# A change to a kernel

A Trainium2 kernel in raw Bass. Each change is traced through the code before it is run; then its result is given, and at the end why.

## The inputs

From the reference program:

~~~python
D_MODEL = 1024
BATCH = 1
SEQ = 512
DEPTH = 1
DEC_BATCH = 8
DEC_SEQ = 1
PAST_LEN = 4096
PAGE_SIZE = 128
HEAD_DIM = 64
N_HEADS_TOTAL = D_MODEL // HEAD_DIM
N_ATT_HEADS = N_HEADS_TOTAL // 2
N_RWKV_HEADS = N_HEADS_TOTAL - N_ATT_HEADS
ATT_WIDTH = N_ATT_HEADS * HEAD_DIM
RWKV_WIDTH = N_RWKV_HEADS * HEAD_DIM
DIL_PATTERNS = ((128, 1), (512, 4), (2048, 16))
MAX_WIN = max(w for w, _ in DIL_PATTERNS)
Q_BLOCK = 128
DECAY_LORA = max(32, int(round(1.8 * D_MODEL ** 0.5 / 32.0)) * 32)
AAA_LORA = max(32, int(round(1.8 * D_MODEL ** 0.5 / 32.0)) * 32)
GATE_LORA = max(32, int(round(0.6 * D_MODEL ** 0.8 / 32.0)) * 32)
D_FF = 256 * int(round(8 * D_MODEL / 3 / 256))
CONV_W = 3
LN_EPS = 1e-5
GN_EPS = 64e-5
ALPHA = (2.0 * DEPTH) ** 0.25
BETA = (8.0 * DEPTH) ** -0.25
RW_SPLITS = (RWKV_WIDTH, 2 * RWKV_WIDTH, 3 * RWKV_WIDTH, 3 * RWKV_WIDTH + DECAY_LORA, 3 * RWKV_WIDTH + DECAY_LORA + AAA_LORA)
IN_COLS = 3 * ATT_WIDTH + RW_COLS
~~~

The reference program's inputs, by name, type and shape:

~~~text
x_prompt: float32 [1, 512, 1024]
x_sample: float32 [8, 1, 1024]
cache_k_win: float32 [1, 8, 2048, 8, 64]
cache_v_win: float32 [1, 8, 2048, 8, 64]
state_shift: float32 [1, 8, 1024]
state_wkv: float32 [1, 8, 8, 64, 64]
state_conv: float32 [1, 8, 2, 2816]
w_in: float32 [1, 1024, 3360]
mu_shift: float32 [1, 1824]
w0: float32 [1, 512]
w_lora_up: float32 [1, 64, 512]
a0: float32 [1, 512]
a_lora_up: float32 [1, 64, 512]
g_lora_up: float32 [1, 160, 512]
k_k: float32 [1, 512]
k_a: float32 [1, 512]
r_k: float32 [1, 8, 64]
gn_w: float32 [1, 512]
gn_b: float32 [1, 512]
w_out: float32 [1, 1024, 1024]
ln1_g: float32 [1, 1024]
ln1_b: float32 [1, 1024]
w_ffn_in: float32 [1, 1024, 5632]
conv_w: float32 [1, 3, 2816]
conv_b: float32 [1, 2816]
w_ffn_out: float32 [1, 2816, 1024]
ln2_g: float32 [1, 1024]
ln2_b: float32 [1, 1024]
~~~

## The kernel

This version passes the check below. Parts that the changes do not touch are left out, as marked.

~~~python
import math
from contextlib import ExitStack
import numpy as np
import concourse.bass as bass
from concourse import mybir
F32 = mybir.dt.float32
F32R = mybir.dt.float32r
ALU = mybir.AluOpType
ACT = mybir.ActivationFunctionType
AX = mybir.AxisListType.X
P = 128
D = 1024
T = 512
B = 8
HD = 64
H = 8
AW = H * HD
KT = D // P
FF = 2816
FT = FF // P
GL = 160
PAST = 2048
TB = T // P
# ... lines 24 to 26 left out
TC = T + B
TH = TC // 2
# ... lines 29 to 59 left out
Q = TH // 4
# ... lines 61 to 64 left out
NSB = 3
# ... lines 66 to 72 left out
CH = 64
NCH = T // CH
NLEV = 6
# ... lines 76 to 82 left out
C_GB = C_GW + CC
C_L1G = C_GB + CC
C_L1B = C_L1G + KT
C_L2G = C_L1B + KT
C_L2B = C_L2G + KT
C_CW = C_L2B + KT
C_CB = C_CW + 3 * FT
C_EPS = C_CB + FT
C_QUAD = C_EPS + 2
# ... lines 92 to 94 left out
def shape_constants():
# ... lines 96 to 106 left out
    lev = np.zeros((P, NLEV + 1, CH), np.float32)
    for l in range(NLEV):
        row, at = k[:, None] >> l, t[None, :] >> l
        if l == 0:
# ... lines 111 to 118 stand in the diff
    slope = 2.0 ** -np.arange(1, H + 1)
    c["abias"] = np.where(n > 0, np.log(np.maximum(n, 1)) - slope[:, None, None] * dist, NEG).astype(np.float32)
    far = np.full((NSB, P), -1)
# ... lines 122 to 127 left out
    c["sbias"] = np.tile(sb.reshape(H, NSB * P), (B, 1)).astype(np.float32)
    r = i - 40 * (i // 32)
    c["own_head"] = ((r[:, None] == np.arange(AW)[None, :] // HD) & (r[:, None] < H)).astype(np.float32)
# ... lines 131 to 136 left out
def layer(nc, a):
    perm = ExitStack()
    def sem(name):
        return perm.enter_context(nc.semaphore(name))
# ... lines 141 to 144 left out
    banks = perm.enter_context(nc.psum_tensor("banks", [P, 8, 512], F32))
# ... lines 146 to 169 left out
    def col(k):
        return par[:, k:k + 1]
    mixer = ExitStack()
    centre = sb(mixer, "centre", [P, P])
    level = sb(mixer, "level", [P, NLEV + 1, CH])
# ... lines 175 to 222 left out
    sprob = sb(pb2, "sprob", [P, NSB, B * H])
# ... lines 224 to 232 left out
    lower = sb(pb2, "lower", [P, H, 2, CH])
    xx = sb(pb2, "xx", [P, H, 2, CH])
# ... lines 235 to 264 left out
    x1_hi = sb(pc, "x1_hi", [P, KT, TC], F32R)
# ... lines 266 to 273 left out
    lst = sb(pc, "lst", [P, 6, Q])
# ... lines 275 to 327 left out
    s_pback = sem("s_pback")
    s_prob = sem("s_prob")
# ... lines 330 to 369 left out
    x0_done = sem("x0_done")
    p_ps = sem("p_ps")
# ... lines 372 to 377 stand in the diff
    wu_done = sem("wu_done")
    mr_ps = sem("mr_ps")
# ... lines 380 to 409 left out
    ln_mb = sem("ln_mb")
    ln_c = sem("ln_c")
# ... lines 412 to 418 stand in the diff
    gp_ready = sem("gp_ready")
    tail_done = sem("tail_done")
# ... lines 421 to 429 left out
        def own(signal):
            count[signal.name] = count.get(signal.name, 0) + 1
            engine.wait_ge(signal, count[signal.name])
# ... lines 433 to 444 left out
    def span(half):
        return slice(half * TH, (half + 1) * TH)
# ... lines 447 to 457 left out
    def _(sp):
# ... lines 459 to 467 left out
        def bias(h):
            if h >= 2:
                sp.wait_ge(a_biased, H * (h // 2))
# ... lines 471 to 507 left out
        for half in range(2):
# ... lines 509 to 601 left out
        for l in range(L_FF, N_LATE):
            weights(N_IN + l)
        sp.wait_ge(tail_done, FT)
# ... lines 605 to 611 stand in the diff
    def _(pool):
        own = settled(pool)
        def w_low(l):
# ... lines 615 to 617 left out
            pool.tensor_tensor(lo[:, 0:n * P], w_raw[:, s % 2, 0:n * P], hi[:, 0:n * P].bitcast(F32), ALU.subtract)\
# ... lines 619 to 623 left out
        for r in range(NKV):
            pool.memset(kv[96:P, r * NSB * AW:(r + 1) * NSB * AW], 0.0).then_inc(zeroed, 1)
            own(zeroed)
        def products(b):
# ... lines 628 to 630 left out
            rows = kv[:, r * NSB * AW:(r + 1) * NSB * AW].rearrange("p (t n) -> p t n", t=NSB)
            pool.tensor_tensor(rows, rows, qs[:, b % 2, :].unsqueeze(1).broadcast_to([P, NSB, AW]), ALU.mult)\
                .then_inc(q_used, 1)
            own(q_used)
            x = kv[:, r * NSB * AW:(r + 1) * NSB * AW].rearrange("p (g d) -> p g d", d=HD)
            pool.tensor_tensor(x[:, :, 0:HD // 2], x[:, :, 0:HD // 2], x[:, :, HD // 2:HD], ALU.add).then_inc(s_prod, 1)
# ... lines 637 to 654 left out
        step(swk, swk, swt[:, :, :], ALU.subtract)
        step(swt[:, :, :], vals(sval[:, :]), keys(2), ALU.mult)
        step(swk, swk, swt[:, :, :], ALU.add)
        step(swt[:, :, :], swk, keys(0), ALU.mult)
        def gate_parts(u):
# ... lines 660 to 667 left out
            own(gn_g)
            pool.tensor_tensor(unit(gw_gate[:, u % 2, 1, :], u), unit(gsb, u), unit_of(rw[:, J_V:J_V + CC, :], u), ALU.mult)\
                .then_inc(gn_g, 1)
# ... lines 671 to 677 stand in the diff
            own(ln_lo_odd)
        pool.wait_ge(y_landed, 32)
        w_low(0)
# ... lines 681 to 702 left out
    def _(ac):
        own = settled(ac)
        def w_high(s):
# ... lines 706 to 708 left out
            ac.activation(w_hi[:, s % 2, :], w_raw[:, s % 2, :], ACT.Copy).then_inc(w_hi_ready, 1)
            own(w_hi_ready)
        def late_high(l):
# ... lines 712 to 728 left out
            ac.activation(w_at(l)[0][:, 0:n * P], w_raw[:, s % 2, 0:n * P], ACT.Copy).then_inc(w_hi_ready, 1)
# ... lines 730 to 733 left out
        for half in range(2):
            for q in range(KT // 2):
                x, t = slice(half * XH, (half + 1) * XH), slice(2 * q, 2 * q + 2)
                ac.wait_ge(x_landed[4 * half + q], 16)
                ac.activation(x_hi[:, t, x], att[:, t, x], ACT.Copy).then_inc(x_hi_ready, 1)
                own(x_hi_ready)
        def evac(s, half):
# ... lines 741 to 757 left out
            ac.activation(out, banks[:, (2 * s + half) % 3, 0:XH], ACT.Copy).then_inc(in_copied, 1)
# ... lines 759 to 764 left out
        def att_exp(u):
# ... lines 766 to 769 left out
            ac.activation(x, x, ACT.Exp, bias=nmax[:, u:u + 1], accum_out=rsum[:, u:u + 1]).then_inc(a_exp, 1)
            own(a_exp)
        def pt_copy(u):
# ... lines 773 to 777 left out
            ac.activation(pt[:, u % 2, 0:n], banks[:, 4 - u % 2, 0:n], ACT.Copy).then_inc(a_pt, 1)
            own(a_pt)
        def att_mix(c):
            ac.wait_ge(a_pv, TB * (c + 1))
            ac.activation(mixa_hi[:, c, 0:T], banks[:, 5, :], ACT.Copy).then_inc(a_mix_hi, 1)
            own(a_mix_hi)
        def low_sigmoid(c):
            ac.wait_ge(lora_ps, c + 1)
            for dst, bias, b in ((yy, C_W0, 6), (aa, C_A0, 3)):
                ac.activation(dst[:, c, :].rearrange("p (a b) -> p a b", a=2), banks[:, b:b + 2, 0:XH], ACT.Sigmoid,
                              bias=col(bias + c)).then_inc(lora_out, 1)
# ... lines 789 to 795 left out
        def decays(c):
# ... lines 797 to 801 left out
            for i, sign in enumerate((-DEC, DEC)):
                ac.activation(edec[:, i, :, :], cum[:, c, :, :], ACT.Exp, scale=sign).then_inc(edec_done, 1)
                own(edec_done)
        for s in range(N_IN + 1):
# ... lines 806 to 821 left out
            if s == 7:
                ac.wait_ge(kk_cl, 1)
                ac.activation(knorm[:, :], knorm[:, :], ACT.Sqrt).then_inc(n_root, 1)
# ... lines 825 to 838 left out
        def rows_copy(i):
            ac.wait_ge(s_rows_ps, i + 1)
            ac.activation(srow[0:B, i * AW:(i + 1) * AW], banks[0:B, 7, :], ACT.Copy).then_inc(s_rows, 1)
            own(s_rows)
        def vt_copy(tb):
            ac.wait_ge(vt_ps, tb + 1)
            ac.activation(vt[:, tb, :], banks[:, 6, :], ACT.Copy).then_inc(vt_done, 1)
            own(vt_done)
        def x0_copy(n, g):
            ac.wait_ge(x0_ps, 2 * n + g + 1)
            ac.activation(xx[:, 4 * g:4 * g + 4, :, :].rearrange("p h a s -> p a h s"),
# ... lines 850 to 855 stand in the diff
                .then_inc(b1_done, 1)
            own(b1_done)
        def wu_copy(n):
            for g, b in enumerate((3, 6)):
                ac.wait_ge(wu_ps, 2 * n + g + 1)
                ac.activation(nwu[:, 4 * g:4 * g + 4, :], banks[:, b, :].rearrange("p (h v) -> p h v", h=4),
                              ACT.Copy, scale=-1.0).then_inc(wu_done, 1)
                own(wu_done)
        def ny_copy(n):
            ac.wait_ge(ny_ps, n + 1)
            for j, b in enumerate((6, 2)):
                for c in range(CC):
                    x = slice(c * HD, (c + 1) * HD)
                    ins = ac.activation(nv[:, j, x], banks[:, b, x], ACT.Copy, scale=dec[:, c, 2 * n + j:2 * n + j + 1])
                ins.then_inc(nv_done, 1)
                own(nv_done)
            for j, b in enumerate((6, 2)):
                q = 2 * n + j
                ac.activation(yy[:, :, q * CH:(q + 1) * CH],
                              banks[:, b, 256:512].rearrange("p (c t) -> p c t", c=CC), ACT.Copy)\
                    .then_inc(y0_done, 1)
                own(y0_done)
        def token_copy(n, i):
            ac.wait_ge(bt_ps, 3 * n + i + 1)
            if i >= 1:
                ac.activation((atok if i == 2 else ktok)[:, :], banks[:, 6, :], ACT.Copy).then_inc(bt_done, 1)
            else:
                ac.activation(rhs2[:, :, 0:HD], banks[:, 6, :].rearrange("p (h k) -> p h k", h=H), ACT.Copy)\
# ... lines 884 to 886 left out
        ac.activation(gath[:, :, 1, :], gath[:, :, 1, :], ACT.Exp, scale=-DEC).then_inc(ga_exp, 1)
        own(ga_exp)
        ac.wait_ge(ends_in, 2 * CC)
        ac.activation(dec[:, :, :], dec[:, :, :], ACT.Exp, scale=DEC).then_inc(ends_done, 1)
# ... lines 891 to 897 left out
        vt_copy(0)
        rows_copy(2)
# ... lines 900 to 916 stand in the diff
                        ac.activation(rw[:, J_V + c, :], rw[:, J_V + c, :], ACT.Identity, bias=col(C_GB + c))\
# ... lines 918 to 928 stand in the diff
                    own(lo_act)
                    late_high(0)
# ... lines 931 to 940 left out
        def gate_copy(u):
# ... lines 942 to 945 left out
            ac.activation(gsb[:, 0:w], banks[:, 5, 0:w], ACT.Copy).then_inc(gn_gs, 1)
# ... lines 947 to 954 left out
        def gn_root(u):
# ... lines 956 to 959 left out
            ac.activation(gsd[:, 0:w], banks[:, 5, 0:w], ACT.Sqrt, bias=col(C_EPS + 1)).then_inc(n_root, 1)
            own(n_root)
        def gn_high(u):
            ac.wait_ge(gn_o, u + 1)
            ac.activation(mixed(mixb_hi, u), unit(gyc, u), ACT.Copy).then_inc(gn_hi, 1)
# ... lines 965 to 979 left out
        ac.activation(yy[:, :, T + 1:XC:2], banks[:, 7, CC * B:2 * CC * B].rearrange("p (c b) -> p c b", c=CC), ACT.Copy)\
# ... lines 981 to 1003 left out
        def ln_square(half, i):
# ... lines 1005 to 1008 left out
            ac.activation(lsq[:, i % 2, :, :], z[:, 2 * i:2 * i + 2, span(half)], ACT.Square).then_inc(n_sq, 1)
            own(n_sq)
        def ln_root(half):
            ac.wait_ge(n_sum, SQ_L + KT // 2 * (half + 1))
# ... lines 1013 to 1026 stand in the diff
                ln_square(half, i)
                if half == 0 and i in (1, 3):
# ... lines 1029 to 1037 stand in the diff
        for f in range(FT):
            i = 2 * f
            ac.wait_ge(late_used, i + 1)
# ... lines 1041 to 1043 left out
            ac.activation(gp[:, f % 2, 2:2 + TC].rearrange("p (a b) -> p a b", a=2), pair_of(i)[:, :, 0:TH], ACT.Copy)\
# ... lines 1045 to 1056 left out
            ac.activation(h_hi[:, f, :], hh[:, :], ACT.Copy).then_inc(h_hi_ready, 1)
# ... lines 1058 to 1064 left out
        def l2_last(half):
            ac.wait_ge(z_ready, (Z_2 + KT - 1) + half + 1)
            ac.activation(zsq[:, KT - 1, half, :], z[:, KT - 1, span(half)], ACT.Square).then_inc(n_sq, 1)
            own(n_sq)
        def l2_root(half):
            ac.wait_ge(l2_var, half + 1)
# ... lines 1071 to 1087 stand in the diff
            l2_shift(1, c)
    @block.vector
    def _(ve):
        own = settled(ve)
# ... lines 1092 to 1096 left out
        def tt(out, a0, a1, op):
            return ve.tensor_tensor(out, a0, a1, op)
        def stt(out, a0, s, a1, op0, op1):
            return ve.scalar_tensor_tensor(out, a0, s, a1, op0, op1)
        def w_low(s):
            ve.wait_ge(w_hi_ready, s + 1)
            tt(w_lo[:, s % 2, :], w_raw[:, s % 2, :], w_hi[:, s % 2, :].bitcast(F32), ALU.subtract).then_inc(w_lo_ready, 1)
            own(w_lo_ready)
        w_low(0)
        for half in range(2):
            for q in range(KT // 2):
                x, t = slice(half * XH, (half + 1) * XH), slice(2 * q, 2 * q + 2)
                ve.wait_ge(x_hi_ready, 4 * half + q + 1)
                tt(x_lo[:, t, x], att[:, t, x], x_hi[:, t, x].bitcast(F32), ALU.subtract).then_inc(x_lo_ready, 1)
# ... lines 1111 to 1114 left out
        def shift(s):
# ... lines 1116 to 1120 left out
            link(tt(out, prev, cur, ALU.subtract))
            stt(out, out, col(C_MU + j), cur, ALU.mult, ALU.add).then_inc(rw_ready, 1)
            own(rw_ready)
        def soft(u):
# ... lines 1125 to 1131 left out
            stt(x, banks[:, 6 + u % 2, 0:n], HD ** -0.5, abias[:, h % 2, T - n:T], ALU.mult, ALU.add).then_inc(a_biased, 1)
# ... lines 1133 to 1135 left out
        def scale(u):
# ... lines 1137 to 1141 left out
        def mix_lo(c):
            ve.wait_ge(a_mix_hi, c + 1)
            tt(mixa_lo[:, c, 0:T], banks[:, 5, :], mixa_hi[:, c, 0:T].bitcast(F32), ALU.subtract).then_inc(a_mix_lo, 1)
            own(a_mix_lo)
        def key_in(c):
            ve.tensor_scalar(rw[:, J_KK + c, :], rw[:, J_K + c, :], col(C_KK + c), None, ALU.mult).then_inc(kk_in, 1)
            own(kk_in)
        def decay_sums(c):
# ... lines 1150 to 1155 left out
            tt(x, x, refs[:, c, :].unsqueeze(2).broadcast_to([P, NCH, CH + 1]), ALU.subtract).then_inc(ends_in, 1)
# ... lines 1157 to 1160 left out
        def key_norm(c):
# ... lines 1162 to 1165 left out
            tt(kk2, kk2, banks[:, b:b + 2, 0:XH], ALU.mult).then_inc(kk_ap, 1)
# ... lines 1167 to 1170 left out
        def transform(c):
            link(stt(yy[:, c, :], rw[:, J_R + c, :], col(C_RK + c), rw[:, J_K + c, :], ALU.mult, ALU.mult))
            ve.wait_ge(edec_done, 2 * c + 2)
            for x, e in ((rw[:, J_KK + c, 0:T], edec[:, 0, :, 0:CH]), (rw[:, J_R + c, 0:T], edec[:, 0, :, 1:CH + 1]),
                         (aa[:, c, 0:T], edec[:, 1, :, 1:CH + 1]), (rw[:, J_K + c, 0:T], edec[:, 1, :, 1:CH + 1])):
                x = x.rearrange("p (n t) -> p n t", t=CH)
                tt(x, x, e, ALU.mult).then_inc(qb_done, 1)
                own(qb_done)
        for s in range(N_IN + 1):
# ... lines 1180 to 1208 left out
            if 0 <= k < TICKS:
                for p in range(2):
                    soft(2 * k + p)
                for p in range(2):
                    scale(2 * k + p)
            if s in S_SHAPE:
                transform(S_SHAPE.index(s))
        eye = level[:, NLEV, :]
        def inverse_start(n, g):
            ve.wait_ge(sc_ps, 2 * n + g + 1)
            hs = slice(4 * g, 4 * g + 4)
            tt(lower[:, hs, :, :].rearrange("p (c b) a s -> p b c (a s)", b=2),
# ... lines 1221 to 1224 left out
        def key_masks(n):
            ve.wait_ge(pc_ps, 3 * n + 1)
            for p in range(2):
                tt(ms[:, n % 2, p::2, CH:3 * CH], banks[:, post_bank(n, p), :].rearrange("p (c s) -> p c s", c=CC),
                   causal[:, 0:2 * CH].unsqueeze(1).broadcast_to([P, CC, 2 * CH]), ALU.mult).then_inc(sc_done, 1)
                own(sc_done)
        def value_mask(n, p):
            ve.wait_ge(pc_ps, 3 * n + p + 2)
            tt(ms[:, n % 2, p::2, 0:CH], banks[:, value_bank(n, p), 0:256].rearrange("p (c s) -> p c s", c=CC),
               causal[:, CH:2 * CH].unsqueeze(1).broadcast_to([P, CC, CH]), ALU.mult).then_inc(sc_done, 1)
            own(sc_done)
        def halves(n, l):
            for g in range(2):
                k = (NLEV - 1) * 2 * n + 2 * (l - 1) + g
                hs = slice(4 * g, 4 * g + 4)
                ve.wait_ge(p_ps, k + 1)
                tt(lower[:, hs, 1, :], banks[:, 4 * g, 0:256].rearrange("p (h s) -> p h s", h=4),
                   level[:, l, :].unsqueeze(1).broadcast_to([P, 4, CH]), ALU.mult).then_inc(p_done, 1)
                own(p_done)
        def update(n, l, g):
            k = (NLEV - 1) * 2 * n + 2 * (l - 1) + g
# ... lines 1246 to 1257 stand in the diff
            for j, b in enumerate((2, 3)):
                q = 2 * n + j
                tt(mt[:, j, :].rearrange("p (c k) -> p c k", c=CC),
                   banks[:, b, 0:256].rearrange("p (c k) -> p c k", c=CC),
                   eye.unsqueeze(1).broadcast_to([P, CC, CH]), ALU.add).then_inc(mr_done, 1)
                own(mr_done)
                r = rw[:, J_R:J_R + CC, q * CH:(q + 1) * CH]
                tt(r, r, banks[:, b, 256:512].rearrange("p (c t) -> p c t", c=CC), ALU.add).then_inc(mr_done, 1)
                own(mr_done)
        def chain_state(q):
# ... lines 1268 to 1270 left out
            else:
                ve.wait_ge(ch_ps, q)
                for c in range(CC):
                    x = slice(c * HD, (c + 1) * HD)
                    ins = stt(st[:, q + 1, x], banks[:, 3, x], dec[:, c, q:q + 1], nv[:, q % 2, x], ALU.mult, ALU.add)
            ins.then_inc(st_done, 1)
            own(st_done)
        def add_y(n):
# ... lines 1279 to 1282 left out
            tt(y, y, banks[:, 2, :].rearrange("p (c t) -> p c t", c=CC)[:, :, skip:P], ALU.add).then_inc(yi_done, 1)
            own(yi_done)
        def bonus(c):
# ... lines 1286 to 1289 left out
            tt(v, banks[:, b:b + 2, 0:XH], v, ALU.mult).then_inc(bo_done, 1)
            own(bo_done)
        def s_score(b):
            r = b % NKV
            ve.wait_ge(s_prod, b + 1)
            ve.tensor_reduce(sscore[:, :, b * H:(b + 1) * H],
                             kv[:, r * NSB * AW:(r + 1) * NSB * AW].rearrange("p (t h d) -> p t h d", t=NSB, d=HD)
                             [:, :, :, 0:HD // 2],
                             AX, ALU.add).then_inc(s_red, 1)
# ... lines 1299 to 1310 left out
        def own_heads(g):
            ve.wait_ge(bsel_landed, 32)
            ve.wait_ge(s_pv, NSB * (g + 1))
            tt(sown[:, g, :], banks[:, 7, :], low_up[:, :], ALU.mult).then_inc(s_own, 1)
            own(s_own)
        def state_sum(i):
# ... lines 1317 to 1320 left out
            ve.tensor_reduce(ssa[:, i, :], swt[:, :, :], AX, ALU.add).then_inc(sw_y if i else sw_sa, 1)
# ... lines 1322 to 1382 left out
        def rwkv_sum(half, m):
            ve.wait_ge(o_ps, (Z_A, Z_B)[half] + m + 1)
            tt(z[:, m, span(half)], z[:, m, span(half)], banks[:, 2 * (m % 2), 0:TH], ALU.add).then_inc(z_ready, 1)
            own(z_ready)
        def gn_gted(u):
            ve.wait_ge(n_sq, SQ_G + u + 1)
            ve.wait_ge(gn_g, 2 * u + 1)
            tt(unit(gyc, u), unit(banks[:, 4, :], u), unit(gw_gate[:, u % 2, 0, :], u), ALU.mult).then_inc(gn_ya, 1)
# ... lines 1391 to 1398 left out
        def gn_out(u):
# ... lines 1400 to 1402 left out
            tt(unit(gyc, u), unit(gyc, u), unit(gw_gate[:, u % 2, 1, :], u), ALU.add).then_inc(gn_o, 1)
            own(gn_o)
        def gn_low(u):
            ve.wait_ge(gn_hi, u + 1)
            tt(mixed(mixb_lo, u), unit(gyc, u), mixed(mixb_hi, u).bitcast(F32), ALU.subtract).then_inc(gn_lo, 1)
# ... lines 1408 to 1421 left out
        tt(mixa_lo[:, :, T:TC], banks[:, 7, 0:CC * B].rearrange("p (c b) -> p c b", c=CC),
           mixa_hi[:, :, T:TC].bitcast(F32), ALU.subtract).then_inc(s_mix_lo, 1)
# ... lines 1424 to 1445 left out
        rwkv_sum(0, 0)
        gn_out(3)
        rwkv_sum(0, 1)
        gn_low(3)
        gn_gted(4)
        rwkv_sum(0, 2)
        gn_recip(4)
        rwkv_sum(0, 3)
        gn_out(4)
        gn_low(4)
        for m in range(4, KT):
            rwkv_sum(0, m)
        def ln_mean(half):
# ... lines 1459 to 1461 left out
            ve.tensor_scalar(lst[:, 0, :], banks[:, (3, 7)[half], 0:Q], 1.0 / D, None, ALU.mult)\
                .then_inc(ln_m, 1)
            own(ln_m)
        def across(b):
            return banks[:, b, 0:TH].unsqueeze(1).broadcast_to([P, 2, TH])
        def ln_centre(half, i):
            ve.wait_ge(ln_mb, half + 1)
            x = z[:, 2 * i:2 * i + 2, span(half)]
            tt(x, x, across(1), ALU.subtract).then_inc(ln_c, 1)
            own(ln_c)
        def ln_recip(half):
            ve.wait_ge(n_root, RT_L + half + 1)
            if half:
# ... lines 1475 to 1495 stand in the diff
            own(ln_lo_even)
        ln_mean(0)
# ... lines 1498 to 1504 left out
        rwkv_sum(1, 0)
        ln_centre(0, 3)
        rwkv_sum(1, 1)
# ... lines 1508 to 1537 stand in the diff
            base = T + 2 + B
            g = gp[:, f % 2, :]
            ve.wait_ge(gp_ready, f + 1)
# ... lines 1541 to 1548 left out
            link(ve.tensor_scalar(cv[:, 0:n], g[:, 2:GW], col(C_CW + 2 * FT + f), col(C_CB + f), ALU.mult, ALU.add))
            link(stt(cv[:, 0:n], g[:, 1:GW - 1], col(C_CW + FT + f), cv[:, 0:n], ALU.mult, ALU.add))
            stt(cv[:, 0:n], g[:, 0:n], col(C_CW + f), cv[:, 0:n], ALU.mult, ALU.add).then_inc(cv_ready, 1)
# ... lines 1552 to 1554 left out
            tt(hh[:, :].rearrange("p (a b) -> p a b", a=2), act[:, :].rearrange("p (a b) -> p a b", a=2),
               pair_of(2 * f + 1)[:, :, 0:TH], ALU.mult).then_inc(hh_ready, 1)
            own(hh_ready)
            ve.wait_ge(h_hi_ready, f + 1)
            tt(h_lo[:, f, :], hh[:, :], h_hi[:, f, :].bitcast(F32), ALU.subtract).then_inc(h_lo_ready, 1)
            own(h_lo_ready)
        def down_sum(m):
# ... lines 1562 to 1564 left out
            stt(z2, z2, ALPHA, banks[:, b:b + 2, 0:TH], ALU.mult, ALU.add).then_inc(z_ready, 1)
# ... lines 1566 to 1569 left out
        ve.tensor_scalar(lst[:, 0:2, :], banks[:, 6, 0:2 * Q].rearrange("p (a b) -> p a b", a=2),
# ... lines 1571 to 1573 left out
        shift2 = banks[:, 4:6, 0:TH]
        for c in range(KT - 1):
            x = z[:, c, :].rearrange("p (a b) -> p a b", a=2)
            tt(x, x, shift2, ALU.subtract).then_inc(ln_c, 1)
            own(ln_c)
        x = z[:, KT - 1, :].rearrange("p (a b) -> p a b", a=2)
        stt(x, x, ALPHA, shift2, ALU.mult, ALU.subtract).then_inc(ln_c, 1)
        own(ln_c)
        def l2_last(half):
            ve.wait_ge(late_used, (2 * FT + len(DOWN) * (KT - 1)) + half + 1)
            tt(z[:, KT - 1, span(half)], z[:, KT - 1, span(half)], banks[:, 2 + half, 0:TH], ALU.add)                .then_inc(z_ready, 1)
            own(z_ready)
        def l2_stats(half):
# ... lines 1587 to 1589 left out
            ve.tensor_scalar(lst[:, 2, :], banks[:, (6, 0)[half], 0:Q], 1.0 / D, None, ALU.mult)\
                .then_inc(ln_m, 1)
            own(ln_m)
            link(tt(lst[:, 5, :], lst[:, 2, :], lst[:, 2, :], ALU.mult))
            stt(lst[:, 3, :], banks[:, (7, 1)[half], 0:Q], 1.0 / D, lst[:, 5, :], ALU.mult, ALU.subtract)\
                .then_inc(l2_var, 1)
            own(l2_var)
        def l2_centre(half, i):
            ve.wait_ge(ln_mb, 3 + half + 1)
            x = z[:, 2 * i:2 * i + 2, span(half)]
            link(tt(x, x, across((4, 6)[half]), ALU.subtract))
        def l2_recip(half):
# ... lines 1602 to 1629 stand in the diff
            return pe.matmul(out, l, r, start=start, stop=stop)
        def in_product(s, beside):
            pe.wait_ge(w_lo_ready, s + 1)
# ... lines 1633 to 1647 left out
        def v_tokens(c):
# ... lines 1649 to 1653 left out
            for tb in range(TB):
                ins = pe.transpose(banks[:, 4, tb * P:(tb + 1) * P], att[:, 2 * CC + c, tb * P:tb * P + P], ident[:, :])
# ... lines 1656 to 1743 left out
        def vt_rows(tb):
            if tb == 0:
                pe.wait_ge(rw_ready, N_RW)
            else:
                pe.wait_ge(vt_done, tb)
# ... lines 1749 to 1771 left out
        def decode_scores():
            pe.wait_ge(s_red, B)
            pe.wait_ge(ga_row, 1)
            for t in range(NSB):
                ins = pe.transpose(banks[0:B * H, 7, t * P:(t + 1) * P], sscore[:, t, :], ident[:, :])
            ins.then_inc(s_st, 1)
        def decode_back():
            pe.wait_ge(s_prn, 1)
            for t in range(NSB):
                ins = pe.transpose(banks[:, 7, t * B * H:(t + 1) * B * H], ssoft[:, t * P:(t + 1) * P],
                                   ident[0:B * H, 0:B * H])
            ins.then_inc(s_pback, 1)
        def decode_values(v):
            g, t = divmod(v, NSB)
            landed = (4, 8, 16)[v // 2] if v % 2 == 0 else (8, 12, 16)[v // 2]
            pe.wait_ge(s_prob, 1)
            pe.wait_ge(vs_landed[v % 2], 16 * landed)
            if v == NSB:
                pe.wait_ge(s_own, 1)
            for j in range(4):
                ins = mm(banks[32 * j:32 * j + 32, 7, :], sprob[:, t, 32 * g:32 * g + 32],
                         kv[:, (v % 2) * 4 * AW + j * AW:(v % 2) * 4 * AW + (j + 1) * AW], t == 0, t == NSB - 1)
# ... lines 1794 to 1803 left out
        def rows(j):
            return slice(CH * j, CH * j + CH)
        def inverse_scores(n, g):
            if n == 0:
# ... lines 1808 to 1813 stand in the diff
                    for j in range(2):
                        tok = slice((2 * n + j) * CH, (2 * n + j + 1) * CH)
                        for p in range(2):
# ... lines 1817 to 1844 left out
        def start_inverse(n, g):
            pe.wait_ge(xt_done, 2 * n + g + 1)
            o = slice(0, 4 * CH)
            for j in range(2):
                eye = level[rows(j), NLEV, :]
                for a in range(2):
                    mm(banks[rows(j ^ 1 ^ a), 4 * g + a, o], eye, eye.unsqueeze(1).broadcast_to([CH, 4, CH]), True, False)
            for j in range(2):
                eye = level[rows(j), NLEV, :]
                mm(banks[rows(j), 4 * g + 1, o], eye, lower[rows(j), 4 * g:4 * g + 4, 1, :], False, True)
                for i in range(4):
                    ins = mm(banks[rows(1 - j), 4 * g, i * CH:(i + 1) * CH], lower[rows(j), 4 * g + i, 1, :], eye,
                             False, i == 3)
            ins.then_inc(x0_ps, 1)
        def half_products(n, l, beside=None):
            for g in range(2):
                k = (NLEV - 1) * 2 * n + 2 * (l - 1) + g
                if l == 1:
                    pe.wait_ge(x0_done, 2 * n + g + 1)
                else:
                    pe.wait_ge(d_done, k - 1)
                for i in range(4):
                    h = 4 * g + i
                    for j in range(2):
                        ins = mm(banks[rows(j), 4 * g, i * CH:(i + 1) * CH], lower[rows(1 - j), h, 0, :],
                                 xx[rows(1 - j), h, 0, :])
# ... lines 1871 to 1887 stand in the diff
            pe.wait_ge(sc_done, 4 * n + 4)
            if n >= 1:
                pe.wait_ge(yi_done, n)
        def value_side(n, h, j):
            ins = mm(banks[rows(j), 2, h * HD:(h + 1) * HD], ms[rows(j), n % 2, h, CH:2 * CH],
                     vt[rows(j), n, h * HD:(h + 1) * HD])
            if h == H - 1 and j == 1:
                ins.then_inc(b1_ps, 1)
        def solved_waits(n):
            pe.wait_ge(b1_done, n + 1)
            pe.wait_ge(bt_done, 3 * n + 3)
            pe.wait_ge(d_done, 2 * (NLEV - 1) * (n + 1))
# ... lines 1900 to 1989 left out
        for n in range(TB):
            for l in range(1, NLEV):
                if n >= 1 and l == 1:
                    value_waits(n - 1)
                    half_products(n, l, lambda h, j: value_side(n - 1, h, j))
                elif n >= 1 and l == 2:
                    solved_waits(n - 1)
# ... lines 1997 to 2002 stand in the diff
                    key_scores(n)
                if n >= 1 and l in (2, 3):
# ... lines 2005 to 2013 left out
                if l < NLEV - 1:
# ... lines 2015 to 2030 left out
            if n < TB - 1:
                inverse_scores(n + 1, 0)
                to_tokens(n, 0)
                full_products(n, NLEV - 1, 0)
# ... lines 2035 to 2037 left out
                full_products(n, NLEV - 1, 1)
# ... lines 2039 to 2054 left out
        pe.wait_ge(d_done, 2 * (NLEV - 1) * TB)
        pe.wait_ge(st_done, NCH - 2)
        pe.wait_ge(yi_done, TB - 1)
        def parts(out, l, c0, count, hi, lo, cols, first, last, beside=None):
# ... lines 2059 to 2068 left out
        def attn_out(t, beside=None):
# ... lines 2070 to 2075 left out
            parts(banks[:, attn_bank(t), 0:TH], m // 2, CC * (m % 2), CC, lambda k: mixa_hi[:, k, :],
                  lambda k: mixa_lo[:, k, :], span(half), True, True, beside).then_inc(o_ps, 1)
        def rwkv_out(half, m):
# ... lines 2079 to 2083 left out
            parts(banks[:, 2 * (m % 2), 0:TH], L_RW + m // 2, CC * (m % 2), CC, lambda k: mixb_hi[:, k, :],
                  lambda k: mixb_lo[:, k, :], span(half), True, True).then_inc(o_ps, 1)
# ... lines 2086 to 2172 left out
        def chunk_sums(at, x, first, last):
            for g in range(4):
                ins = mm(banks[32 * g:32 * g + 32, at[0], at[1]:at[1] + Q], ones32[:, :], x[:, g * Q:(g + 1) * Q], first, last)
# ... lines 2176 to 2180 left out
        def ln_sum(half, c):
# ... lines 2182 to 2184 left out
            ins = chunk_sums(((3, 7)[half], 0), z[:, c, span(half)], c == 0, c == KT - 1)
            if c == KT - 1:
                ins.then_inc(ln_s, 1)
        def ln_mean(half):
# ... lines 2189 to 2191 left out
            spread(1, lst[:, 0, :]).then_inc(ln_mb, 1)
        def ln_var(half, i):
            pe.wait_ge(n_sq, SQ_L + KT // 2 * half + i + 1)
            for j in range(2):
                ins = chunk_sums(((3, 7)[half], Q), lsq[:, i % 2, j, :], i + j == 0, i == KT // 2 - 1 and j == 1)
            ins.then_inc(n_sum, 1)
# ... lines 2198 to 2204 stand in the diff
        gate(4)
        rwkv_out(0, 1)
        gn_centre(4)
# ... lines 2208 to 2224 left out
        ln_var(0, 0)
        ln_var(0, 1)
        rwkv_out(1, 0)
        ln_var(0, 2)
        rwkv_out(1, 1)
        ln_var(0, 3)
# ... lines 2231 to 2235 left out
        def x1_hi_of(half, wait):
            def part(k):
# ... lines 2238 to 2240 left out
                return x1_hi[:, k, :]
            return part
        def ffn_half(i, half, beside=None):
# ... lines 2244 to 2246 left out
            ins = parts(pair_of(i)[:, half, 0:TH], L_FF + i, 0, KT, x1_hi_of(half, i == 0), lambda k: x1_lo[:, k, :],
                        span(half), True, True, beside)
            if half:
                ins.then_inc(late_used, 1)
        def second_mean(k):
            if k == 1:
                for c in range(KT - 3, KT):
                    ln_sum(1, c)
# ... lines 2255 to 2265 stand in the diff
        ffn_half(2, 0, second_spread)
        ffn_half(3, 0)
        for i in range(4):
            ffn_half(i, 1)
        def whole(out, l, count, hi, lo, first, last):
            pe.wait_ge(w_late_ready, l + 1)
            wh, wl = w_at(l)
            for k in range(count):
                c = slice(k * P, (k + 1) * P)
                xh, xl = hi(k), lo(k)
                for t, (w, x) in enumerate(((wh, xh), (wh, xl), (wl, xh))):
                    for half in range(2):
                        ins = mm(out[:, half, 0:TH], w[:, c], x[:, span(half)], first and k + t == 0,
                                 last and k == count - 1 and t == 2)
            return ins
        for i in range(4, 2 * FT):
            f, up = divmod(i, 2)
            pe.wait_ge(hh_ready if up else gp_ready, f - 1)
            whole(pair_of(i), L_FF + i, KT, lambda k: x1_hi[:, k, :], lambda k: x1_lo[:, k, :], True, True)\
# ... lines 2285 to 2291 left out
        def both_sums(b, at, x, first, last):
            x = x.rearrange("p (a g q) -> p a g q", a=2, g=4)
            for g in range(4):
                ins = mm(banks[32 * g:32 * g + 32, b, at:at + 2 * Q].rearrange("p (a q) -> p a q", a=2), ones32[:, :],
                         x[:, :, g, :], first, last)
# ... lines 2297 to 2312 left out
        def l2_mean(half):
            pe.wait_ge(ln_m, 3 + half + 1)
            spread((4, 6)[half], lst[:, 2, :]).then_inc(ln_mb, 1)
        def l2_spread(half):
            pe.wait_ge(n_inv, RT_M + half + 1)
            spread((5, 7)[half], lst[:, 4, :]).then_inc(n_spread, 1)
# ... lines 2319 to 2330 left out
        def beside_last(half, i, k):
            if (half, i, k) == (0, 0, 3):
                l2_sum(KT - 2)
            if (half, i, k) == (0, 1, 0):
                pe.wait_ge(ln_m, 2 + 1)
                spread(4, lst[:, 0, :])
                spread(5, lst[:, 1, :]).then_inc(ln_mb, 1)
# ... lines 2338 to 2347 left out
        for half in range(2):
# ... lines 2349 to 2383 left out
    rows = [mu_tiles] + [w[n].reshape(-1, P) for n in
                         ("w0", "a0", "k_k", "k_a", "r_k", "gn_w", "gn_b", "ln1_g", "ln1_b", "ln2_g", "ln2_b",
                          "conv_w", "conv_b")]
# ... lines 2387 to 2426 left out
~~~

## The check

Each version is built for the chip and then run in the instruction-level simulator with its race detector on. The run must end, and the outputs must be finite and agree with the reference within bounds. A version can fail by a data race, a semaphore race, a deadlock, NaN or inf, wrong values, a read of memory that it has not written, or a refusal by the build. The simulator fills memory that was never written with NaN and refuses most reads of bytes that still belong to an earlier tile. The race detector takes semaphore waits and drains, with what follows from them, as order. Queue order serves between TensorE's matmuls and transposes, except in the row-tile case below; on another engine it does not order a compute instruction's write after an earlier compute instruction's read, whatever the distance. It also counts as data races, when nothing orders them, two engines on one PSUM bank and 32-partition quadrant, reads included; two matmuls from different row tiles of one tiling mode into one bank and quadrant; and two Pool instructions in which different Q7 cores both read or both write the same 16 partitions, the cores being counted from each operand's start partition. A wait on an engine's compute instruction covers its earlier compute instructions. Most reads of SBUF or PSUM bytes last written under another tensor's name are refused, padding included.

## Change 1, to the kernel above

~~~diff
--- before.py
+++ after.py
@@ -111,8 +111,9 @@
             row, at = at, row
         lev[:, l] = (row % 2 == 1) & (at == row - 1)
     lev[:, NLEV] = k[:, None] == t[None, :]
+    before, upto = k[:, None] < t[None, :], k[:, None] <= t[None, :]
+    lev[:, 1:NLEV] *= -1
     c["level"] = lev
-    before, upto = k[:, None] < t[None, :], k[:, None] <= t[None, :]
     c["causal"] = np.concatenate([before, upto, before, -lev[:, 0]], 1).astype(np.float32)
     dist = (T - P) + i[:, None] - np.arange(T)[None, :]
     n = (dist >= 0) * ((dist <= 128) * 1 + (dist % 4 == 0) * 1 + (dist % 16 == 0) * 1)
@@ -372,6 +373,7 @@
     p_done = sem("p_done")
     d_ps = sem("d_ps")
     d_done = sem("d_done")
+    xg_done = sem("xg_done")
     b1_ps = sem("b1_ps")
     b1_done = sem("b1_done")
     wu_ps = sem("wu_ps")
@@ -412,7 +414,6 @@
     ln_n = sem("ln_n")
     ln_hi = sem("ln_hi")
     ln_z = sem("ln_z")
-    ln_zv = sem("ln_zv")
     ln_lo_even = sem("ln_lo_even")
     ln_lo_odd = sem("ln_lo_odd")
     l2_var = sem("l2_var")
@@ -605,7 +606,7 @@
         sp.dma_start(a["conv_out"], tail[:, :, :]).then_inc(outs, 16)
         for half in range(2):
             for c in range(0, KT, 2):
-                sp.wait_ge(ln_z, KT + KT * half + c + 2)
+                sp.wait_ge(ln_z, 2 * KT + KT * half + c + 2)
                 sp.dma_start(a["y_out"][:, c:c + 2, span(half)], z[:, c:c + 2, span(half)]).then_inc(outs, 16)
         sp.wait_ge(outs, 16 * (3 + KT))
     @block.gpsimd
@@ -671,7 +672,7 @@
             own(gn_g)
         def odd_low(half, i):
             pool.wait_ge(ln_hi, KT * half + 2 * i + 2)
-            pool.wait_ge(ln_zv, 2 * half + i // 2 + 1)
+            pool.wait_ge(ln_z, KT * half + 2 * i + 2)
             x = slice(2 * i, 2 * i + 2)
             pool.tensor_tensor(x1_lo[:, x, span(half)], z[:, x, span(half)], x1_hi[:, x, span(half)].bitcast(F32),
                                ALU.subtract).then_inc(ln_lo_odd, 1)
@@ -850,6 +851,12 @@
                           banks[:, 4 * g:4 * g + 2, 0:256].rearrange("p a (h s) -> p a h s", h=4), ACT.Copy)\
                 .then_inc(x0_done, 1)
             own(x0_done)
+        def x_copy(n, l):
+            for g in range(2):
+                ac.wait_ge(d_ps, (NLEV - 1) * 2 * n + 2 * (l - 1) + g + 1)
+                ac.activation(xx[:, 4 * g:4 * g + 4, 1, :], banks[:, 4 * g + 1, 256:512].rearrange("p (h s) -> p h s", h=4),
+                              ACT.Copy).then_inc(xg_done, 1)
+                own(xg_done)
         def b1_copy(n):
             ac.wait_ge(b1_ps, n + 1)
             ac.activation(rhs2[:, :, HD:2 * HD], banks[:, 2, :].rearrange("p (h v) -> p h v", h=H), ACT.Copy)\
@@ -900,17 +907,29 @@
         ac.wait_ge(ga_ps, 1)
         ac.activation(sixr[:, :], banks[0:6 * B, 7, :], ACT.Copy).then_inc(ga_row, 1)
         own(ga_row)
-        for tb in range(1, TB):
-            vt_copy(tb)
+        vt_copy(1)
+        x_copy(0, 1)
+        vt_copy(2)
+        vt_copy(3)
+        for l in range(2, NLEV - 1):
+            x_copy(0, l)
         ac.wait_ge(att_left, 16)
         for n in range(TB):
             if n >= 1:
                 b1_copy(n - 1)
+                x_copy(n, 1)
                 if n == TB - 1:
                     ac.wait_ge(s_max, 1)
                     ac.activation(ssoft, ssoft, ACT.Exp, bias=sstat[:, 0:1], accum_out=sstat[:, 1:2]).then_inc(s_exp, 1)
                     own(s_exp)
                 wu_copy(n - 1)
+                x_copy(n, 2)
+                if n == TB - 1:
+                    ac.wait_ge(s_pback, 1)
+                    ac.activation(sprob[:, :, :], banks[:, 7, 0:NSB * B * H].rearrange("p (t n) -> p t n", t=NSB),
+                                  ACT.Copy).then_inc(s_prob, 1)
+                    own(s_prob)
+                x_copy(n, 3)
                 if n == 1:
                     for c in range(CC):
                         ac.wait_ge(bo_done, c + 1)
@@ -918,11 +937,8 @@
                             .then_inc(vb_done, 1)
                         own(vb_done)
                 if n == TB - 1:
-                    ac.wait_ge(s_pback, 1)
-                    ac.activation(sprob[:, :, :], banks[:, 7, 0:NSB * B * H].rearrange("p (t n) -> p t n", t=NSB),
-                                  ACT.Copy).then_inc(s_prob, 1)
-                    own(s_prob)
                     token_copy(n, 0)
+                x_copy(n, 4)
                 ny_copy(n - 1)
                 if n == TB - 1:
                     ac.activation(rw[:, J_G:J_G + 2, :], rw[:, J_G:J_G + 2, :], ACT.Sigmoid).then_inc(lo_act, 1)
@@ -1013,14 +1029,12 @@
             ac.activation(lst[:, 1, :], banks[:, (3, 7)[half], Q:2 * Q], ACT.Sqrt,
                           bias=col(C_EPS), scale=1.0 / D).then_inc(n_root, 1)
             own(n_root)
-        def ln_high(half, c):
-            ac.wait_ge(ln_n, KT // 2 * half + c // 2 + 1)
-            ac.activation(x1_hi[:, c, span(half)], z[:, c, span(half)], ACT.Identity, scale=col(C_L1G + c),
-                          bias=col(C_L1B + c)).then_inc(ln_hi, 1)
+        def ln_shift(half, c):
+            ac.wait_ge(ln_n, KT * half + c + 1)
+            ac.activation(x1_hi[:, c, span(half)], z[:, c, span(half)], ACT.Identity, bias=col(C_L1B + c))\
+                .then_inc(ln_hi, 1)
             own(ln_hi)
-        def ln_shift(half, c):
-            ac.activation(z[:, c, span(half)], z[:, c, span(half)], ACT.Identity, scale=col(C_L1G + c),
-                          bias=col(C_L1B + c)).then_inc(ln_z, 1)
+            ac.activation(z[:, c, span(half)], z[:, c, span(half)], ACT.Identity, bias=col(C_L1B + c)).then_inc(ln_z, 1)
             own(ln_z)
         for half in range(2):
             for i in range(KT // 2):
@@ -1029,9 +1043,7 @@
                     late_high(L_FF + i // 2)
             ln_root(half)
             for c in range(KT):
-                ln_high(half, c)
-                if c // 2 % 2 == 0:
-                    ln_shift(half, c)
+                ln_shift(half, c)
             if half == 0:
                 late_high(L_FF + 2)
                 late_high(L_FF + 3)
@@ -1071,17 +1083,17 @@
             ac.activation(lst[:, 4, :], lst[:, 3, :], ACT.Sqrt, bias=col(C_EPS)).then_inc(n_root, 1)
             own(n_root)
         def l2_shift(half, c):
-            ac.wait_ge(ln_n, KT + KT // 2 * half + c // 2 + 1)
-            ac.activation(z[:, c, span(half)], z[:, c, span(half)], ACT.Identity, scale=col(C_L2G + c),
-                          bias=col(C_L2B + c)).then_inc(ln_z, 1)
+            ac.wait_ge(ln_n, 2 * KT + KT * half + c + 1)
+            ac.activation(z[:, c, span(half)], z[:, c, span(half)], ACT.Identity, bias=col(C_L2B + c)).then_inc(ln_z, 1)
             own(ln_z)
-        ac.activation(lst[:, 4, 0:1], col(C_EPS), ACT.Sqrt)
         for c in range(KT - 1):
             l2_square(c)
         l2_last(0)
         l2_root(0)
+        for c in range(5):
+            l2_shift(0, c)
         l2_last(1)
-        for c in range(KT):
+        for c in range(5, KT):
             l2_shift(0, c)
         l2_root(1)
         for c in range(KT):
@@ -1246,12 +1258,12 @@
             hs = slice(4 * g, 4 * g + 4)
             ve.wait_ge(d_ps, k + 1)
             if l < NLEV - 1:
-                x = xx[:, hs, :, :].rearrange("p h a s -> p a h s")
-                tt(x, x, banks[:, 4 * g:4 * g + 2, 256:512].rearrange("p a (h s) -> p a h s", h=4), ALU.subtract)\
+                tt(xx[:, hs, 0, :], xx[:, hs, 0, :], banks[:, 4 * g, 256:512].rearrange("p (h s) -> p h s", h=4), ALU.add)\
                     .then_inc(d_done, 1)
             else:
+                ve.wait_ge(xg_done, 2 * (NLEV - 2) * (n + 1))
                 tt(xf[:, hs, :], xx[:, hs, 1, :], banks[:, 4 * g + 1, 256:512].rearrange("p (h s) -> p h s", h=4),
-                   ALU.subtract).then_inc(d_done, 1)
+                   ALU.add).then_inc(d_done, 1)
             own(d_done)
         def transitions(n):
             ve.wait_ge(mr_ps, n + 1)
@@ -1475,21 +1487,14 @@
                 ve.wait_ge(n_spread, SP_L + 1)
             ve.reciprocal(lst[:, 2, :], lst[:, 1, :]).then_inc(n_inv, 1)
             own(n_inv)
-        def ln_scale(half, i):
+        def ln_scale(half, c):
             ve.wait_ge(n_spread, SP_L + half + 1)
-            x = z[:, 2 * i:2 * i + 2, span(half)]
-            tt(x, x, across(5), ALU.mult).then_inc(ln_n, 1)
+            stt(z[:, c, span(half)], z[:, c, span(half)], col(C_L1G + c), banks[:, 5, 0:TH], ALU.mult, ALU.mult)\
+                .then_inc(ln_n, 1)
             own(ln_n)
-        def odd_shift(half, i):
-            ve.wait_ge(ln_hi, KT * half + 2 * i + 2)
-            for c in (2 * i, 2 * i + 1):
-                ins = ve.tensor_scalar(z[:, c, span(half)], z[:, c, span(half)], col(C_L1G + c), col(C_L1B + c),
-                                       ALU.mult, ALU.add)
-            ins.then_inc(ln_zv, 1)
-            own(ln_zv)
         def even_low(half, i):
             ve.wait_ge(ln_hi, KT * half + 2 * i + 2)
-            ve.wait_ge(ln_z, KT // 2 * half + i + 2)
+            ve.wait_ge(ln_z, KT * half + 2 * i + 2)
             x = slice(2 * i, 2 * i + 2)
             tt(x1_lo[:, x, span(half)], z[:, x, span(half)], x1_hi[:, x, span(half)].bitcast(F32), ALU.subtract)\
                 .then_inc(ln_lo_even, 1)
@@ -1508,30 +1513,29 @@
         ln_recip(0)
         rwkv_sum(1, 2)
         ln_scale(0, 0)
+        ln_scale(0, 1)
         rwkv_sum(1, 3)
-        ln_scale(0, 1)
+        ln_scale(0, 2)
         rwkv_sum(1, 4)
-        ln_scale(0, 2)
-        odd_shift(0, 1)
+        ln_scale(0, 3)
+        ln_scale(0, 4)
         rwkv_sum(1, 5)
-        ln_scale(0, 3)
+        ln_scale(0, 5)
+        ln_scale(0, 6)
+        rwkv_sum(1, 6)
+        ln_scale(0, 7)
         even_low(0, 0)
-        rwkv_sum(1, 6)
-        odd_shift(0, 3)
         rwkv_sum(1, 7)
         ln_mean(1)
         even_low(0, 2)
         for i in range(KT // 2):
             ln_centre(1, i)
         ln_recip(1)
-        ln_scale(1, 0)
-        ln_scale(1, 1)
-        ln_scale(1, 2)
-        even_low(1, 0)
-        odd_shift(1, 1)
-        ln_scale(1, 3)
+        for c in range(KT):
+            ln_scale(1, c)
+            if c == 4:
+                even_low(1, 0)
         even_low(1, 2)
-        odd_shift(1, 3)
         ve.wait_ge(c_landed, 16)
         link(ve.memset(gp[:, :, 0:2], 0.0))
         for f in range(FT):
@@ -1602,28 +1606,28 @@
             ve.wait_ge(n_root, RT_M + half + 1)
             ve.reciprocal(lst[:, 4, :], lst[:, 4, :]).then_inc(n_inv, 1)
             own(n_inv)
-        def l2_scale(half, i):
+        def l2_scale(half, c):
             ve.wait_ge(n_spread, SP_M + half + 1)
-            x = z[:, 2 * i:2 * i + 2, span(half)]
-            tt(x, x, across((5, 7)[half]), ALU.mult).then_inc(ln_n, 1)
+            stt(z[:, c, span(half)], z[:, c, span(half)], col(C_L2G + c), banks[:, (5, 7)[half], 0:TH],
+                ALU.mult, ALU.mult).then_inc(ln_n, 1)
             own(ln_n)
         l2_last(0)
         l2_stats(0)
         l2_recip(0)
         for i in range(KT // 2):
             l2_centre(0, i)
-        l2_scale(0, 0)
-        l2_scale(0, 1)
+        for c in range(5):
+            l2_scale(0, c)
         l2_last(1)
+        for c in range(5, KT):
+            l2_scale(0, c)
         l2_stats(1)
-        l2_scale(0, 2)
-        l2_scale(0, 3)
         l2_centre(1, 0)
         l2_recip(1)
         for i in range(1, KT // 2):
             l2_centre(1, i)
-        for i in range(KT // 2):
-            l2_scale(1, i)
+        for c in range(KT):
+            l2_scale(1, c)
     @block.tensor
     def _(pe):
         def mm(out, l, r, start=True, stop=True):
@@ -1808,6 +1812,7 @@
                 pe.wait_ge(qb_done, 4 * CC)
             else:
                 pe.wait_ge(p_done, 2 * (NLEV - 1) * n - 1 + g)
+                pe.wait_ge(xg_done, 2 * (NLEV - 2) * n - 1 + g)
             for i in range(2):
                 c = 2 * g + i
                 for a in range(2):
@@ -1871,17 +1876,25 @@
                         if beside:
                             beside(h, j)
                 ins.then_inc(p_ps, 1)
+        def keep(n, l, g):
+            if l > 1:
+                pe.wait_ge(xg_done, 2 * ((NLEV - 2) * n + l - 2) + g + 1)
+            for j in range(2):
+                mm(banks[rows(j), 4 * g + 1, 256:512], level[rows(j), NLEV, :], xx[rows(j), 4 * g:4 * g + 4, 1, :], True, False)
         def full_products(n, l, g):
             k = (NLEV - 1) * 2 * n + 2 * (l - 1) + g
             pe.wait_ge(p_done, k + 1)
-            if l == NLEV - 1 and n + 1 < TB:
+            last = l == NLEV - 1
+            if last:
+                pe.wait_ge(xg_done, 2 * (NLEV - 2) * n + 2 * (NLEV - 2) - 1 + g)
+            if last and n + 1 < TB:
                 pe.wait_ge(sc_ps, 2 * n + g + 3)
             for i in range(4):
                 h = 4 * g + i
                 o = slice(256 + i * CH, 256 + (i + 1) * CH)
                 for j in range(2):
-                    ins = mm(banks[rows(j), 4 * g + 1, o], lower[rows(j), h, 1, :], xx[rows(j), h, 1, :])
-                    if l < NLEV - 1:
+                    ins = mm(banks[rows(j), 4 * g + 1, o], lower[rows(j), h, 1, :], xx[rows(j), h, 1, :], last, last or i == 3)
+                    if not last:
                         ins = mm(banks[rows(1 - j), 4 * g, o], xx[rows(j), h, 1, :], lower[rows(j), h, 1, :])
             ins.then_inc(d_ps, 1)
         def value_waits(n):
@@ -1997,6 +2010,9 @@
                     half_products(n, l, lambda h, j: solved(n - 1, h, j))
                 else:
                     half_products(n, l)
+                if l < NLEV - 1:
+                    keep(n, l, 0)
+                    keep(n, l, 1)
                 if n >= 1 and l == 3:
                     step_terms(n - 1)
                 if n >= 1 and l == 1:
@@ -2198,7 +2214,7 @@
         def ln_spread(half):
             pe.wait_ge(n_inv, RT_L + half + 1)
             if half:
-                pe.wait_ge(ln_n, KT // 2)
+                pe.wait_ge(ln_n, KT)
             spread(5, lst[:, 2, :]).then_inc(n_spread, 1)
         rwkv_out(0, 0)
         gn_spread(3)
@@ -2255,11 +2271,11 @@
             if k == 4:
                 ln_mean(1)
         def second_var(k):
-            if k in (1, 4):
-                ln_var(1, 2 * (k // 4))
-                ln_var(1, 2 * (k // 4) + 1)
+            if k in (2, 5):
+                ln_var(1, 2 * (k // 5))
+                ln_var(1, 2 * (k // 5) + 1)
         def second_spread(k):
-            if k == 0:
+            if k == 2:
                 ln_spread(1)
         ffn_half(0, 0, second_mean)
         ffn_half(1, 0, second_var)
~~~

### Trace

1. Hunks in order.
- `shape_constants`: `before, upto` move up; `lev[:, 1:NLEV] *= -1`.
- Semaphores: `xg_done` added, `ln_zv` removed.
- sp: `ln_z` target for `y_out`. Pool: `odd_low` waits on `ln_z`.
- ACT: new `x_copy` (banks 1 and 5, columns 256:512, into `xx[..., 1, :]`), calls spread over the n loop, `sprob` copy moved; `ln_high` merged into `ln_shift`; `l2_shift` reordered, Sqrt preload removed.
- DVE: `update` adds and, for l < 5, handles slot 0 only; the gain moves into `ln_scale`/`l2_scale`; `odd_shift` removed; orders changed.
- PE: `xg_done` wait in `inverse_scores`; `keep`; accumulating `full_products`; `ln_spread` target; `second_var`/`second_spread` positions.

2. Sign. `halves` multiplies by `level[:, l, :]` for l = 1..5, now −mask, so `lower[..., 1, :]` is negated. Both full products are linear in it, and `update` now uses ALU.add. `causal` uses `-lev[:, 0]`, and slice 0 is untouched. Slice NLEV, the identity, is outside `1:NLEV`. `before, upto` depend on k and t, which the loop does not rebind. The algebra is the old one.

3. Accumulation. `keep` writes `banks[rows(j), 4 * g + 1, 256:512]` with start True, then `full_products` uses `start=last`, False for l = 1..4. The Trainium skill's PSUM page says a first matmul clears bits over the whole bank × written quadrants and that a later one without the flag adds where bits are set. Does a start in `full_products` clear them? Its other matmul, default start True, targets bank 4g, a different bank. For l = 5 no `keep` runs and start is True. The four slices 256+64i lie inside the 256 columns `keep` set, so all add.

4. Could another matmul start in bank 1 or 5 between `keep` and `full_products`? Printed PE work there uses banks 2, 3, 6 and 7; `half_products` uses 0 and 4. `post_bank` and `value_bank` are left out, so that place stays undecided; no printed line puts them in 1 or 5. `inverse_scores(n + 1, 0)` comes only at l = 5, after every accumulated group.

5. Row tiles. `keep` runs row tile j into partitions of rows(j); `full_products` into bank 4g+1 also reads rows(j) and writes rows(j); `start_inverse` with a = 1 gives j ^ 1 ^ 1 = j. Among these matmuls there is one row tile per bank × quadrant, so queue order serves between them. The operand form [64, 4, 64] into 256 flat columns is the one `start_inverse` uses.

6. `xg_done` counts, 8 per n. `x_copy(n, l)` g brings it to 2(4n + l−1) + g + 1. `keep(n, l, g)` wants 2(4n + l−2) + g + 1, exactly the copy at l−1: for n=0, l=2, g=0 that is 1; for n=3, l=4, g=1 it is 30. `full_products` at l=5 wants 8n + 7 + g, the copy at l=4. `update` at l=5 wants 8(n+1). `inverse_scores(n)` wants 8n − 1 + g, the l=4 copy of n−1. All reachable, and the PE targets are tight.

7. Hazards on slot 1 and banks 1/5. `x_copy` waits `d_ps`, which covers PE's earlier reads of slot 1 by `keep` and `full_products`. At l=1, `half_products` has waited `x0_done` for both g, so `keep` reads written values and the x0 read of the bank is over. ACT reads bank 4g+1 while DVE reads only bank 4g, so no shared bank. At l=5 DVE reads bank 4g+1 after the last ACT copy. `half_products` reads slot 0 only, and `d_done` covers that.

8. Could ACT order deadlock? For n ≥ 1: `b1_copy(n-1)` needs half products at l=1, before `full_products(n, 1)`; `x_copy(n, 1)` follows; `solved_waits` needs `b1_done`; `wu_copy` needs the products beside l=2; `keep(n, 3)` needs `x_copy(n, 2)`, behind `wu_copy`. Consistent. At n=3 the `sprob` copy stands before `x_copy(3, 3)`, so `decode_back` must be issued before `keep(3, 4)`; `token_copy(3, 0)` stands before `x_copy(3, 4)`; `vt_copy(2)` and `vt_copy(3)` follow `x_copy(0, 1)`. The PE places of `decode_back`, `to_tokens(3, 0)` and `vt_rows` are left out. The printed order gives no cycle.

9. LN1 counts. `ln_n` rises once per c: 8 per half, 16 for LN1. `ln_shift` waits KT·half+c+1, and `ln_spread(1)` waits 8, all half-0 readers of bank 5. `ln_z` also gives 16, so LN2 starts at 2·KT in `l2_shift` and sp. `even_low`/`odd_low` wait KT·half+2i+2 on both signals, hence after the in-place shift.

10. Removed `odd_shift`: DVE no longer writes odd pairs. `down_sum` reads z tile 6 and DVE's later stt reads z tile 7, both now written by ACT, while DVE's last `ln_z` wait is 8+4+2 = 14. Is there a race? Pool `odd_low(1, 3)` waits `ln_z` 16, and the PE products need that x1 low part before `late_used` lets the sums run. The exact `x1_hi_of` wait is left out, but that part was already needed there.

11. LN1 order. `even_low(0, 0)` needs shifts 0 and 1, scaled long before. `ln_mean(1)` precedes `even_low(0, 2)`, while PE does the last `ln_sum(1, c)` at k=1, before tile 4 is needed. `second_var` gives i = 0,1 at k=2 and 2,3 at k=5. `ln_spread(1)` at k=2 in product 2 follows those, so `n_root` and `n_inv` come. The stt has z in SBUF, a [P, 1] scalar in SBUF and one PSUM tensor: legal.

12. LN2. DVE: scales 0–4, `l2_last(1)`, scales 5–7, `l2_stats(1)`. ACT: shifts 0–4, `l2_last(1)`, shifts 5–7, `l2_root(1)`. Each wait is met by an earlier entry on the other queue. `l2_root(1)` overwrites `lst[:, 4, :]` after `l2_var` 2, which follows DVE's `n_spread` wait for half 0. The removed Sqrt preload signalled nothing.

13. Weighing. No printed line yields a fault. The riskiest new access is `keep`'s group in banks 1 and 5; `pe.wait_ge(xg_done, ...)` orders it, and step 3's bank split keeps its bits. Residual risk is the hidden `value_bank` and the PE order in step 8. The forecast is a pass.

Verdict before the run: it passes the check (chance of passing: 74 in 100).

### Result

The version passed the check. It also gave the right result on a Trainium2 chip.

## Why change 1 passed

A near version failed with a data race:

~~~text
PsumBankConflict: PSUM bank conflict (core 0): PE WRITE(banks) and the earlier Activation READ(banks) both use PSUM bank 1, partitions 64-95, and nothing orders them: the earlier instruction is Activation instruction #203 and engine PE is only synchronized with Activation instructions through #202.
Prior Instruction I-1611 : ACT Activation wait:S[d_ps]>=7 out=[dt.float32@xx_set+64:[[1024, 128], [128, 4], [1, 64]]] in=[dt.float32@banks_set+768:[[4096, 128], [1, 256]], 0, 1, 0] func=ActivationFunctionType.Copy  update:S[xg_done]++1
[cut]
~~~

From that version to this one:

~~~diff
--- before.py
+++ after.py
@@ -1813,4 +1813,5 @@
             else:
                 pe.wait_ge(p_done, 2 * (NLEV - 1) * n - 1 + g)
+                pe.wait_ge(xg_done, 2 * (NLEV - 2) * n - 1 + g)
             for i in range(2):
                 c = 2 * g + i
~~~

The easiest place to break is bank 1 (and 5) at the hand-over from group n to n+1. `update` used to read both banks on DVE, so `pe.wait_ge(p_done, 2 * (NLEV - 1) * n - 1 + g)` in `inverse_scores` covered the reads: `halves` follows `update` on DVE. Now `x_copy` reads `banks[:, 4 * g + 1, 256:512]` on ACT. At n=1, g=0 the `p_done` target is 9, met by `halves(0, 5)`, and DVE waits on `xg_done` only later, in the l=5 `update`.

The near version lacked only `pe.wait_ge(xg_done, 2 * (NLEV - 2) * n - 1 + g)`. Its message names an ACT read with `S[d_ps]>=7`, which is `x_copy(0, 4)` with g=0: 2·3+0+1 = 7. The added wait asks for 8−1+0 = 7, exactly that copy. The PE write has no id; it is likely the first matmul of `inverse_scores(1, 0)` into bank 1. Its output lines are left out, but the wait sits there, and it precedes `full_products(0, 5, 0)`, whose own `xg_done` wait would come too late.

The rule, from the message and the PSUM page: two engines may not touch one bank × quadrant unordered, reads included.

The trace in hindsight. Step 6 decided it: it matched the `inverse_scores` target, "8n − 1 + g, the l=4 copy of n−1", which recounts to 7 at n=1, g=0. No count is false here, but step 10's "DVE no longer writes odd pairs" is too broad: DVE no longer shifts them, yet `ln_scale` still writes every `z[:, c, span(half)]`, odd pairs included; the step's conclusion does not rest on it. The trace never said that this wait guards the bank against PE's overwrite; step 7 stopped at keep, full products and DVE, and step 13 named the accumulation group instead. Steps 4, 8 and 10 rested on left-out lines: `value_bank`, the PE places of `decode_back` and `to_tokens`, and the wait behind `x1_hi_of`. The pass settles those for the checker, and the chip gave the right result.

To carry over. When a PSUM read moves from one engine to another, find each later matmul that overwrites that bank and check that it is ordered after the new reader, directly or through another engine; the old reader's semaphore covers it only if that engine is itself ordered after the new reader, directly or through another engine, before the increment.
